# A change to a kernel

A Trainium2 kernel in raw Bass. Each change is traced through the code before it is run; then its result is given, and at the end why.

## The inputs

From the reference program:

~~~python
D_MODEL = 1024
BATCH = 1
SEQ = 256
DEPTH = 1
HEAD_DIM = 64
ATTN_HEADS = 8
ATTN_WIDTH = ATTN_HEADS * HEAD_DIM
ROPE_DIM = HEAD_DIM // 4
ROPE_THETA = 500000.0
DILATED_PATTERNS = ((128, 1), (512, 4), (2048, 16))
HG_HEADS = 4
HG_EXPAND = 128
HG_VDIM = 128
HG_KDIM = HG_HEADS * HG_EXPAND
HG_WIDTH = HG_HEADS * HG_VDIM
HG_CHUNK = 64
MIX_WIDTH = ATTN_WIDTH + HG_WIDTH
IN_SIZES = (ATTN_WIDTH, ATTN_WIDTH, ATTN_WIDTH, HG_KDIM, HG_KDIM, HG_WIDTH, HG_WIDTH)
IN_COLS = sum(IN_SIZES)
D_FF = 2816
EPS = 1e-6
NEG_INF = -1e30
DEPTH_2 = 2
CHUNK = 64
D_A = D_MODEL // 2
S5_H = 16
S5_G = D_A // S5_H
S5_P = 64
DT_MIN = 1e-3
DT_MAX = 1e-1
D_B = D_MODEL - D_A
POOL_WINDOWS = (2, 4, 8, 16)
POOL_GROUPS = len(POOL_WINDOWS)
POOL_C = D_B // POOL_GROUPS
SB_HEADS = 16
SB_HEAD_DIM = D_MODEL // SB_HEADS
SB_BLOCK = 128
N_EXPERTS = 16
N_EXPERT_GROUPS = 4
EXPERTS_PER_GROUP = N_EXPERTS // N_EXPERT_GROUPS
TOP_K = 2
D_EXPERT = 512
PLE_DIM = 256
LN_EPS = 1e-5
F32 = jnp.float32
def setup_inputs(seed=0):
    out = dict(first_inputs(seed))
    for name, value in second_inputs(seed + 1).items():
        if name != "x":
            out[name + "_2"] = value
    return out
def setup_inputs(seed=0):
    import zlib
    import numpy as np
    out = dict(_drawn_inputs(seed))
    spreads = {}
    factors = {'q_norm': 3.985,
     'k_norm': 4.227,
     's5_lambda_re_2': 64.0,
     's5_b_re_2': 3.438,
     'ffn2_norm': 3.438,
     's5_b_im_2': 6.584,
     's5_c_re_2': 2.778,
     's5_c_im_2': 3.234,
     'ln_ffn_g_2': 2.814,
     'ln_ffn_b_2': 2.954}
    for name, (base, spread) in spreads.items():
        noise = np.random.default_rng([zlib.crc32(name.encode()), seed]).standard_normal(out[name].shape)
        drawn = base * np.exp(spread * noise) if base else spread * noise
        out[name] = jnp.asarray(drawn.astype(out[name].dtype))
    for name, factor in factors.items():
        out[name] = (out[name] * factor).astype(out[name].dtype)
    return out
~~~

## The kernel

This version passes the check below. Parts that the changes do not touch are left out, as marked.

~~~python
from contextlib import ExitStack
import math
import numpy as np
import concourse.bass as bass
from concourse import mybir
from concourse.alu_op_type import AluOpType as ALU
F32 = mybir.dt.float32
I32 = mybir.dt.int32
F32R = mybir.dt.float32r
ACT = mybir.ActivationFunctionType
AX = mybir.AxisListType.X
T = 256
# ... lines 13 to 22 left out
PARAMS = [("n1", 8), ("nm", 8), ("n2", 8), ("lb", 8), ("hgn", 1), ("qn", 64), ("kn", 64), ("lre", 16),
          ("lim", 16), ("ldt", 16), ("sd", 4), ("ps", 4), ("rb", 16), ("rw", 128), ("bre", 512), ("bim", 512)]
CONSTS = [("ident", 128), ("ones", 128), ("tri", 128), ("strict", 128), ("neg", 128), ("abias", 384),
# ... lines 26 to 32 left out
class Op:
    def __init__(self, eng, fn, after):
        self.eng, self.fn, self.after = eng, fn, after
# ... lines 36 to 43 left out
class Queues:
    ENGINES = ("pe", "act", "dve", "pool")
    def __init__(self):
        self.main = {e: [] for e in self.ENGINES + ("sp",)}
        self.q = self.main
    def put(self, eng, fn, *after):
# ... lines 50 to 58 left out
        op = Op(eng, fn, flat)
        (self.main if eng == "sp" else self.q)[eng].append(op)
# ... lines 61 to 83 left out
    def number(self, sems):
        for eng, ops in self.main.items():
            n = 0
            def count(ops, n):
                for op in ops:
                    if op.sem is None and op.wanted:
                        n += 1
                        op.sem, op.value = sems[eng], n
                return n
            for op in ops:
                if isinstance(op, Arms):
                    each = [count(arm[eng], n) for arm in op.arms]
                    n = max(each)
                    op.pads[eng] = [(sems[eng], m, n - m) for m in each]
                    op.ends[eng].sem, op.ends[eng].value = sems[eng], n
                else:
                    n = count([op], n)
    def emit(self, eng, handle):
# ... lines 102 to 124 left out
        def arm(op, which, seen):
            run(op.arms[which][eng], seen)
            sem, at, pad = op.pads[eng][which]
# ... lines 128 to 130 left out
        run(self.main[eng], {})
def build(nc, a):
    Q = Queues()
    ctx = ExitStack()
    with ctx:
# ... lines 136 to 148 left out
        XN = sb("XN", 2048)
# ... lines 150 to 154 left out
        PR = sb("PR", pn)
        CO = sb("CO", cn)
        SM = sb("SM", 640)
        flag = sb("flag", 16, I32)[:, 0:1]
        rwh, rwl = sb("rwh", 128, F32R), sb("rwl", 128, F32R)
        identr, twin = sb("identr", 128, F32R), sb("twin", 128)
        ident2 = twin[:, 0:64]
# ... lines 162 to 185 left out
        def par(name, lo=0, n=None):
            o, w = po[name]
            return PR[:, o + lo:o + lo + (w - lo if n is None else n)]
        def con(name, lo=0, n=None):
            o, w = co[name]
            return CO[:, o + lo:o + lo + (w - lo if n is None else n)]
        ident = con("ident")
        X3 = Xs[:, :].rearrange("p (t d) -> p t d", t=2)
        XN3 = XN[:, :].rearrange("p (t d) -> p t d", t=2)
        XT3 = [x.rearrange("p (k t) -> p k t", k=8) for x in (XTh, XTl)]
        small_at = [0]
        def small(n):
            at = small_at[0]
            small_at[0] += n
            assert small_at[0] <= 640
            return SM[:, at:at + n]
        def pe(fn, *after):
            return Q.put("pe", fn, *after)
        def act(fn, *after):
            return Q.put("act", fn, *after)
        def dve(fn, *after):
            return Q.put("dve", fn, *after)
        def pool(fn, *after):
            return Q.put("pool", fn, *after)
        n_misc = [0]
        def load(dst, src, *after, eng="act"):
            n_misc[0] += 1
            return Q.fixed(Q.put(eng, lambda e: e.dma_start(dst, src), *after), sem(f"d_m{n_misc[0]}"), 16, 16)
# ... lines 214 to 228 left out
        def queue_loads():
            for n, src in enumerate(plan):
# ... lines 231 to 235 left out
                op = Q.put("sp", lambda e, dst=dst, src=src: e.dma_start(dst, src), free if n >= RAW else None)
# ... lines 237 to 239 left out
        def split_block():
# ... lines 241 to 244 left out
            c = act(lambda e: e.copy(h, x), loaded[n], used.get(n - SPLIT))
# ... lines 246 to 248 left out
            for eng, lo, hi in ((dve, 0, cut), (pool, cut, cols)):
                if lo < hi:
                    o = eng(lambda e, f=slice(lo, hi): e.tensor_tensor(l[:, f], x[:, f], h[:, f].bitcast(F32),
                                                                       ALU.subtract), c)
                    split_done[n].append(Q.fixed(o, lo_sem[n % SPLIT], 2 * (n // SPLIT + 1), 2 if cut == cols else 1))
        def pump(more=0):
            while state["split"] < min(len(plan), state["use"] + ahead[0] + more) and (
                    state["split"] < SPLIT or state["split"] - SPLIT in used):
                split_block()
        class Block:
            def __init__(self, src):
                self.n = state["use"]
                state["use"] += 1
                assert plan[self.n].tensor.name == src.tensor.name and plan[self.n].offset == src.offset
                pump()
                assert self.n < state["split"]
                s, cols = self.n % SPLIT * SCOLS, src.shape[-1]
                self.ap = whi[:, s:s + cols], wlo[:, s:s + cols]
                self.here = split_done[self.n]
            def done(self, op):
                used[self.n] = Q.fixed(op, used_sem[self.n % SPLIT], self.n // SPLIT + 1)
            def view(self, **kw):
                (k, v), = kw.items()
                return [x.rearrange(f"p ({k} n) -> p {k} n", **{k: v}) for x in self.ap]
        bank_read = [[] for _ in range(8)]
        turn, held = [0], set()
        def bank(first=0):
            turn[0] += 1
            b = first + turn[0] % (8 - first)
            if b in held:
                return bank(first)
            w = bank_read[b]
            bank_read[b] = []
            return b, w
        def mm(e, out, l, r, start, stop, **kw):
            return e.matmul(out, l, r, start=start, stop=stop, **kw)
        def mm3(e, out, l, r, start, stop):
            mm(e, out, l[0], r[0], start, False)
            mm(e, out, l[0], r[1], False, False)
            return mm(e, out, l[1], r[0], False, stop)
        def both(x, f):
            return [f(y) for y in x]
        def split2(dst, src, ready, free=None, scale=None):
            h, l = dst
            if scale is None:
                c = act(lambda e: e.copy(h, src), ready, free)
# ... lines 295 to 307 stand in the diff
            out = []
            for kp in range(4):
                b, w = bank()
                P = banks[b]
                def go(e, kp=kp, P=P):
                    for k in range(2):
                        for t in range(2):
                            i = e.transpose(P[:, k * 256 + t * 128:k * 256 + t * 128 + 128],
                                            src3[:, t, (2 * kp + k) * 128:(2 * kp + k + 1) * 128], ident)
                    return i
                t = pe(go, w, src_ready, l_con)
                if weight is None:
                    r = split2([x[:, kp * 512:kp * 512 + 512] for x in (XTh, XTl)], P[:, :], t, xt_read)
                else:
                    for k in range(2):
                        i = 2 * kp + k
                        r = split2(both(XT3, lambda x: x[:, i, :]), P[:, k * 256:k * 256 + 256], [t, r] if k else t,
# ... lines 325 to 331 stand in the diff
            for t in range(2):
                s1 = dve(lambda e, t=t: e.tensor_tensor_reduce(XN3[:, t, :], X3[:, t, :], X3[:, t, :], 1.0, 0.0,
                                                               ALU.mult, ALU.add, ss[:, t:t + 1]), x_ready, xn_free)
            s2 = dve(lambda e: e.tensor_scalar(rs, ss, 1.0 / D, 1e-6, ALU.mult, ALU.add), s1)
            s3 = act(lambda e: e.activation(rs, rs, ACT.Sqrt), s2)
            s4 = dve(lambda e: e.reciprocal(rs, rs), s3)
            for t in range(2):
                ready.append(dve(lambda e, t=t: e.tensor_scalar(XN3[:, t, :], X3[:, t, :], rs[:, t:t + 1], None,
                                                                ALU.mult), s4))
            return transposes(XN3, ready, weight, xt_read)
        hs_read, hf_read = [None] * 4, [None] * 4
        def ffn(w13, w2, groups, xt_ready, gates=None, lag=1, HT=(HTh, HTl), first_read=None):
            acc_free = [x for b in range(4) for x in bank_read[b]]
            total = 2 * groups
            slots = 2 * lag + 2
            hTs = both(HT, lambda x: x.rearrange("p (s t) -> p s t", s=slots))
            ht_read = [first_read] * slots
            ready = {}
            def down(g):
                blk = Block(w2[g])
                W = blk.view(c=2)
                def go(e):
                    for c in range(2):
                        n = 2 * g + c
                        for t in range(2):
                            for h in range(2):
                                i = mm3(e, banks[2 * t + h][:, :],
                                        both(hTs, lambda x: x[:, n % slots, t * 128:t * 128 + 128]),
                                        both(W, lambda x: x[:, c, h * 512:h * 512 + 512]), n == 0, n == total - 1)
                    return i
                d = pe(go, ready[2 * g], ready[2 * g + 1], blk.here, acc_free if g == 0 else None)
                blk.done(d)
                ht_read[2 * g % slots] = ht_read[(2 * g + 1) % slots] = d
                return d
            for g in range(groups):
                for c in range(2):
                    n = 2 * g + c
                    blk = Block(w13[n])
                    b, w = bank(4)
                    P = banks[b]
                    def up(e, W=both(blk.ap, lambda x: x.rearrange("p (k c f) -> p k c f", k=8, c=2)), P=P):
                        for half in range(2):
                            for k in range(8):
                                i = mm3(e, P[:, half * 256:half * 256 + 256], both(W, lambda x: x[:, k, half, :]),
                                        both(XT3, lambda x: x[:, k, :]), k == 0, k == 7)
# ... lines 377 to 389 left out
                    ready[n] = hf_read[s] = split2(both(hTs, lambda x: x[:, n % slots, :]), hf, m, ht_read[n % slots])
                    pump()
                if g >= lag:
                    down(g - lag)
                    pump()
            for g in range(groups - lag, groups):
                d = down(g)
                pump()
            return d
        def add_acc(scale_x, scale_acc, ready, x_ready=None):
            out = []
            for b in range(4):
                x = X3[:, b // 2, (b % 2) * 512:(b % 2) * 512 + 512]
# ... lines 403 to 411 left out
        def down_proj(src, lhs3, ready, first=0, kcount=8, between=None):
            free = [x for b in range(first, first + 4) for x in bank_read[b]]
            for g in range(kcount // 2):
                blk = Block(src[g])
                def go(e, g=g, W=blk.view(c=2)):
                    for c in range(2):
                        k = 2 * g + c
                        for t in range(2):
                            for h in range(2):
                                i = mm3(e, banks[first + 2 * t + h][:, :],
                                        both(lhs3, lambda x: x[:, k, t * 128:t * 128 + 128]),
                                        both(W, lambda x: x[:, c, h * 512:h * 512 + 512]), k == 0, k == kcount - 1)
# ... lines 424 to 427 left out
                pump()
# ... lines 429 to 431 left out
        def proj_T(src, rhs3, ready, evac, kcount=8):
            for g in range(src.shape[0]):
# ... lines 434 to 436 left out
                def go(e, W=blk.view(k=kcount), P=P):
                    for c in range(2):
                        for k in range(kcount):
                            i = mm3(e, P[:, c * 256:c * 256 + 256], both(W, lambda x: x[:, k, c * 128:c * 128 + 128]),
                                    both(rhs3, lambda x: x[:, k, :]), k == 0, k == kcount - 1)
# ... lines 442 to 445 left out
                pump()
            return d
        def proj_tok(src, ready, evac):
# ... lines 449 to 451 left out
            for half in range(2):
                blk = Block(src[half])
                W = blk.view(k=4)
                for t, b in ((0, b0), (1, b1)):
                    def go(e, half=half, t=t, b=b, W=W):
                        for k in range(4):
                            i = mm3(e, banks[b][:, :], both(XT3, lambda x: x[:, 4 * half + k, t * 128:t * 128 + 128]),
                                    both(W, lambda x: x[:, k, :]), half == 0 and k == 0, half == 1 and k == 3)
# ... lines 460 to 462 left out
                pump()
# ... lines 464 to 466 left out
        mag = small(16)
        CS4 = CS.rearrange("p (j c t) -> p j c t", j=16, c=2)
        CM3 = [CM[:, 512 * i:512 * i + 512].rearrange("p (j h) -> p j h", j=16) for i in range(3)]
        def tables(free):
            lre, lim, ldt = par("lre"), par("lim"), par("ldt")
            dt_, ang, kk, rr, sn, sh, cs, den, t1, t2, t3, t4, fre, fim = (small(16) for _ in range(14))
            cn, sn2 = small(16), small(16)
            o = act(lambda e: e.activation(dt_, ldt, ACT.Exp), l_par, free)
            o = dve(lambda e: e.tensor_tensor(t1, lre, dt_, ALU.mult), o)
            o_mag = act(lambda e: e.activation(mag, t1, ACT.Exp), o)
            o = dve(lambda e: e.tensor_tensor(ang, lim, dt_, ALU.mult), o)
            o = dve(lambda e: e.tensor_scalar(kk, ang, 1.0 / TWO_PI, MAGIC, ALU.mult, ALU.add), o)
            o = dve(lambda e: e.tensor_scalar(kk, kk, MAGIC, None, ALU.subtract), o)
# ... lines 480 to 482 left out
            o1 = act(lambda e: e.activation(sn, rr, ACT.Sin), o)
# ... lines 484 to 488 left out
            o = dve(lambda e: e.tensor_tensor(t2, mag, sn, ALU.mult), o, o1)
# ... lines 490 to 492 left out
            o = dve(lambda e: e.reciprocal(den, den), o)
            o = dve(lambda e: e.tensor_tensor(fre, t1, lre, ALU.mult), o)
            o = dve(lambda e: e.tensor_tensor(t3, t2, lim, ALU.mult), o)
            o = dve(lambda e: e.tensor_tensor(fre, fre, t3, ALU.add), o)
            o = dve(lambda e: e.tensor_tensor(fre, fre, den, ALU.mult), o)
            o = dve(lambda e: e.tensor_tensor(fim, t2, lre, ALU.mult), o)
            o = dve(lambda e: e.tensor_tensor(t3, t1, lim, ALU.mult), o)
            o = dve(lambda e: e.tensor_tensor(fim, fim, t3, ALU.subtract), o)
            o_f = dve(lambda e: e.tensor_tensor(fim, fim, den, ALU.mult), o)
            craw = [CM3[0], CM3[1]]
            l_c = load(CM[:, 0:1024], a["s5c"], free)
            ctmp, ctm2 = (TMP[:, 512 * i:512 * i + 512].rearrange("p (j h) -> p j h", j=16) for i in range(2))
            def bc(x, n):
                return x.unsqueeze(2).to_broadcast([128, 16, n])
            o = pool(lambda e: e.tensor_tensor(ctmp, craw[0], bc(fre, 32), ALU.mult), o_f, l_c, free)
            o = pool(lambda e: e.tensor_tensor(ctm2, craw[1], bc(fim, 32), ALU.mult))
            o = pool(lambda e: e.tensor_tensor(CM3[2], craw[0], bc(fim, 32), ALU.mult), o)
            o = pool(lambda e: e.tensor_tensor(CM3[0], ctmp, ctm2, ALU.subtract), o)
            o = pool(lambda e: e.tensor_tensor(ctmp, craw[1], bc(fre, 32), ALU.mult), o)
            o = pool(lambda e: e.tensor_tensor(CM3[2], CM3[2], ctmp, ALU.add), o)
            o = pool(lambda e: e.tensor_scalar(CM3[2], CM3[2], -1.0, 0.0, ALU.mult, ALU.add), o)
            o_cm = pool(lambda e: e.tensor_scalar(CM3[1], CM3[0], -1.0, 0.0, ALU.mult, ALU.add), o)
            o = pool(lambda e: e.memset(CS4[:, :, 0, 0:1], 1.0), free)
            o = pool(lambda e: e.memset(CS4[:, :, 1, 0:1], 0.0))
            cur = [pool(lambda e: e.tensor_copy(cn, cs), o_e1), pool(lambda e: e.tensor_copy(sn2, sn), o1), o, o_cm]
            n = 1
            while n < T:
                step = min(16, 1024 // n)
                for j in range(0, 16, step):
                    J = slice(j, j + step)
                    c0, s0 = CS4[:, J, 0, 0:n], CS4[:, J, 1, 0:n]
                    c1, s1 = CS4[:, J, 0, n:2 * n], CS4[:, J, 1, n:2 * n]
                    A, B = (TMP[:, 1024 * i:1024 * i + step * n].rearrange("p (j t) -> p j t", j=step) for i in range(2))
                    cb, sb_ = (x[:, J].unsqueeze(2).to_broadcast([128, step, n]) for x in (cn, sn2))
                    def tt(out, x, y, op, *after):
                        return pool(lambda e: e.tensor_tensor(out, x, y, op), *after)
                    p = tt(A, c0, cb, ALU.mult, cur)
                    p = tt(B, s0, sb_, ALU.mult)
                    p = tt(c1, A, B, ALU.subtract, p)
                    p = tt(A, s0, cb, ALU.mult, p)
                    p = tt(B, c0, sb_, ALU.mult, p)
                    p6 = tt(s1, A, B, ALU.add, p)
                    cur = cur + [p6]
                q1 = pool(lambda e: e.tensor_tensor(t3, cn, cn, ALU.mult), o_f, p6)
                q2 = pool(lambda e: e.tensor_tensor(t4, sn2, sn2, ALU.mult), q1)
                q3 = pool(lambda e: e.tensor_tensor(sn2, sn2, cn, ALU.mult), q2)
                q4 = pool(lambda e: e.tensor_tensor(cn, t3, t4, ALU.subtract), q3)
                q5 = pool(lambda e: e.tensor_scalar(sn2, sn2, 2.0, 0.0, ALU.mult, ALU.add), q4)
# ... lines 541 to 557 stand in the diff
        plan_all(a["ab_in"])
        plan.append(a["pool_w"])
        plan.append(a["w_glu"])
        plan_all(a["ab_out"])
        for i in range(2):
            if i:
                plan_all(a["sb_v"][0], a["sb_v"][1])
                for g in range(4):
                    plan.extend([a["sb_q"][g], a["sb_k"][g]])
                plan_all(a["sb_out"])
            plan_all(a["ple_gate"][i])
            plan.append(a["p"][i])
            plan_all(a["ple_proj"][i])
            first = len(plan)
            plan_ffn(a["moe_w13"][i], a["moe_w2"][i], 32, 2)
            shared.update(range(first, len(plan)))
# ... lines 574 to 579 stand in the diff
        carve = phase()
        F, Gt, G, E1, E2 = (carve(1024) for _ in range(5))
        qk = [carve(1024), carve(1024)]
        V, HI, SHG = carve(1024), carve(1024), carve(1024)
        qkT = [carve(1024), carve(1024)]
        attS, ksT = G, F
        prev = carve(1536)
        NP = 3
        PB = [carve(384) for _ in range(NP)]
        PT = [carve(384) for _ in range(NP)]
        rope_t = PT[NP - 1]
        f_done = []
        def evac_f(g, P, d):
            r = act(lambda e: e.activation(F[:, g * 512:g * 512 + 512], P[:, :], ACT.Sigmoid), d)
            f_done.append(r)
            return [r]
        proj_T(a["w_hf"], XT3, xt, evac_f)
        fg = []
        for h in range(4):
            fh = F[:, h * 256:h * 256 + 256]
            fg.append(dve(lambda e, fh=fh, h=h: e.tensor_scalar(fh, fh, lb1[:, h:h + 1], lbs[:, h:h + 1], ALU.mult,
                                                                ALU.add), f_done[h // 2], lb_ready))
        lg = act(lambda e: e.activation(Gt, F, ACT.Ln), fg)
        kd = dve(lambda e: e.tensor_scalar(F, F, -1.0, 1.0, ALU.mult, ALU.add), lg)
        for h in range(4):
            sl = slice(h * 256, h * 256 + 256)
            sc = dve(lambda e, sl=sl: e.tensor_tensor_scan(G[:, sl], con("seg"), Gt[:, sl], 0.0, ALU.mult, ALU.add),
                     lg, l_con)
        G16 = G.rearrange("p (c t) -> p c t", t=64)
        Gt16 = Gt.rearrange("p (c t) -> p c t", t=64)
        gl = G16[:, :, 63:64]
        df = dve(lambda e: e.tensor_tensor(Gt16, gl.to_broadcast([128, 16, 64]), G16, ALU.subtract), sc)
        e1 = act(lambda e: e.activation(E1, G, ACT.Exp), sc)
        e2 = act(lambda e: e.activation(E2, G, ACT.Exp, scale=-1.0), sc)
        dec = small(16)
        e3 = act(lambda e: e.activation(dec.unsqueeze(2), gl, ACT.Exp), sc)
        e4 = act(lambda e: e.activation(Gt, Gt, ACT.Exp), df)
        k_dec = dve(lambda e: e.tensor_tensor(E2, E2, F, ALU.mult), e2, kd)
        k_st = dve(lambda e: e.tensor_tensor(Gt, Gt, F, ALU.mult), e4)
        z_att = pool(lambda e: e.memset(attS, 0.0), e1, e2, e3, df)
        q_dec = []
        def evac_q(g, P, d):
            s = E1[:, g * 512:g * 512 + 512]
            r = dve(lambda e: e.tensor_tensor(s, s, P[:, :], ALU.mult), d, e1)
            q_dec.append(r)
            return [r]
        proj_T(a["w_hq"], XT3, None, evac_q)
        norm_w = [par("qn"), par("kn")]
        hss = [small(16), small(16)]
        att_ready = [[], []]
        cosv = con("cos").rearrange("p (t i) -> p t i", t=2)
        sinv = con("sin").rearrange("p (t i) -> p t i", t=2)
        rope_free = [None]
        for i in range(2):
            q4 = qk[i].rearrange("p (t h d) -> p t h d", t=2, h=8)
            hs3 = hss[i].rearrange("p (t h) -> p t h", t=2)
            def evac(t, P, d, i=i, q4=q4, hs3=hs3):
# ... lines 637 to 641 left out
                s = dve(lambda e: e.reciprocal(hs3[:, t, :], hs3[:, t, :]), s)
# ... lines 643 to 654 left out
                r = pool(lambda e: e.tensor_tensor(x1, R[0], R[1], ALU.subtract), r)
# ... lines 656 to 680 left out
        hgm = con("hgm").bitcast(I32)
        att_done, ks_done = [], []
        for h in range(4):
            b, w = bank()
            P = banks[b]
            def go(e, h=h, P=P):
# ... lines 687 to 689 left out
                for t in range(2):
                    i = e.transpose(P[:, 256 + t * 128:384 + t * 128], Kst[:, h, t * 128:t * 128 + 128], ident)
# ... lines 692 to 698 left out
            k = act(lambda e, h=h, P=P: e.copy(ksT[:, h * 256:h * 256 + 256], P[:, 256:512]), rd[-1])
# ... lines 700 to 702 left out
        for c in range(3):
# ... lines 704 to 712 left out
            if c == 0:
                s = act(lambda e, P=P: e.copy(prev[:, 0:512], P[:, :]), t)
# ... lines 715 to 722 left out
        rss = small(8)
# ... lines 724 to 744 left out
        s_r = dve(lambda e: e.reciprocal(rss, rss), s)
# ... lines 746 to 756 left out
        def rec_transposes():
            for hp in range(2):
                b, w = bank()
                P = banks[b]
                def go(e, hp=hp, P=P):
                    for k in range(2):
                        for t in range(2):
                            h = 2 * hp + k
                            i = e.transpose(P[:, k * 256 + t * 128:k * 256 + t * 128 + 128],
                                            XN3[:, t, h * 128:h * 128 + 128], ident)
                    return i
                t = pe(go, w, rec_done)
                r = split2([x[:, (4 + 2 * hp) * 256:(6 + 2 * hp) * 256] for x in (XTh, XTl)], P[:, :], t, p_last,
                           par("hgn"))
# ... lines 771 to 774 left out
        for i in range(2):
            q3 = qk[i].rearrange("p (t d) -> p t d", t=2)
            for gp in range(2):
                b, w = bank()
                P = banks[b]
                def go(e, q3=q3, gp=gp, P=P):
                    for k in range(2):
                        for t in range(2):
                            g = 2 * gp + k
                            i = e.transpose(P[:, k * 256 + t * 128:k * 256 + t * 128 + 128],
                                            q3[:, t, g * 128:g * 128 + 128], ident)
                    return i
                t = pe(go, w, att_ready[i])
                r = act(lambda e, i=i, gp=gp, P=P: e.copy(qkT[i][:, gp * 512:gp * 512 + 512], P[:, :]), t)
# ... lines 789 to 791 left out
        abias = con("abias")
        nmax, aden = small(16), small(16)
        pb_free, pt_free = [None] * NP, [None] * NP
        heads = []
        def scores(h):
# ... lines 797 to 811 left out
            x0 = act(lambda e: e.activation(p[:, 0:128], p[:, 0:128], ACT.Exp, bias=nmax[:, 2 * h:2 * h + 1],
                                            accum_out=aden[:, 2 * h:2 * h + 1]), m0)
            x1 = act(lambda e: e.activation(p[:, 128:384], p[:, 128:384], ACT.Exp, bias=nmax[:, 2 * h + 1:2 * h + 2],
                                            accum_out=aden[:, 2 * h + 1:2 * h + 2]), m1)
            s = dve(lambda e: e.reciprocal(aden[:, 2 * h:2 * h + 2], aden[:, 2 * h:2 * h + 2]), x0, x1)
# ... lines 817 to 820 left out
        def turn_p(h, ready):
# ... lines 822 to 824 left out
            def go(e):
                for j in range(3):
                    i = e.transpose(P[:, j * 128:j * 128 + 128], p[:, j * 128:j * 128 + 128], ident)
# ... lines 828 to 830 left out
            r = act(lambda e: e.copy(PT[h % NP], P[:, 0:384]), t, pt_free[h % NP])
# ... lines 832 to 834 left out
        def pv(h, ready):
# ... lines 836 to 839 left out
            o_ = slice((h % 2) * 64, (h % 2) * 64 + 64)
            hv = slice(h * 64, h * 64 + 64)
            p = PT[h % NP]
            def go(e):
                mm(e, P[o_, 0:128], V3[:, 0, hv], p[:, 0:128], True, True)
                mm(e, P[o_, 128:256], V3[:, 0, hv], p[:, 128:256], True, False)
                return mm(e, P[o_, 128:256], V3[:, 1, hv], p[:, 256:384], False, True)
            t = pe(go, w if h % 2 == 0 else None, ready, keep["v"])
            pt_free[h % NP] = t
            if h % 2:
                r = split2(both(XT3, lambda x: x[:, h // 2, :]), P[:, 0:256], t, p_last)
                bank_read[b] = [r]
                mix_ready.append(r)
        sc_r, tp_r = {}, {}
        for i in range(8 + 2):
            if i < 8:
                sc_r[i] = scores(i)
            if 1 <= i <= 8:
                tp_r[i - 1] = turn_p(i - 1, sc_r[i - 1])
            if i >= 2:
                pv(i - 2, tp_r[i - 2])
            if i == 3:
                rec_transposes()
        d = down_proj(a["w_out"], XT3, mix_ready)
        x_ready = add_acc(None, 1.0, d)
        tables_ready = tables(x_ready)
        xt = rms_transpose(x_ready, par("n2"), None, None)
        d = ffn(a["ffn2_w13"], a["ffn2_w2"], 11, xt)
        x_ready = add_acc(None, 0.5, d)
        GB = XN
        bst = small(24)
        mv = small(4)
        rstd = small(2)
        def layer_norm(i, x_ready, xn_free):
            l_g = load(GB[:, 0:1024], a["ln_g"][i].partition_broadcast(128), xn_free)
            l_b = load(GB[:, 1024:2048], a["ln_b"][i].partition_broadcast(128), xn_free)
            st = bst.rearrange("p (t h s) -> p t h s", t=2, h=2)
            mv2 = mv.rearrange("p (t s) -> p t s", t=2)
            for t in range(2):
                for h in range(2):
                    s = dve(lambda e, t=t, h=h: e.bn_stats(st[:, t, h, :], X3[:, t, h * 512:h * 512 + 512]),
                            x_ready)
            for t in range(2):
                s_ = dve(lambda e, t=t: e.bn_aggr(mv2[:, t, :], st[:, t, :, :]), s)
            s = dve(lambda e: e.tensor_scalar(rstd, mv2[:, :, 1], 1e-5, None, ALU.add), s_)
# ... lines 885 to 896 stand in the diff
            uT, vT = XN[:, 0:1024], XN[:, 1024:2048]
            yh, yl = carve(1024, F32R), carve(1024, F32R)
            ygs = [x.rearrange("p (k t) -> p k t", k=4) for x in (yh, yl)]
            NB = 3
            at0 = carve.at[0]
            BU, PA, PBB, WW = ([carve(512), carve(512)] for _ in range(4))
            for n, x in enumerate((BU, PA, PBB, WW)):
                x.append(place(f"scan{n}", xt_at + 512 * n + (1024 if n > 1 else 0), 512))
            pa, pb_ = (place(f"pool_sum{i}", rest + at0 - 2048 + 1024 * i, 1024) for i in range(2))
            sg = place("glu", rest + at0, 1024)
            ZZ, P1, P2 = PA, PBB, BU
            yg = vT
            uT3 = uT.rearrange("p (k t) -> p k t", k=4)
            vT3 = vT.rearrange("p (k t) -> p k t", k=4)
            yg3 = yg.rearrange("p (k t) -> p k t", k=4)
            got = {}
            def project(half):
                def evac(g, P, d):
                    dst = (uT, vT)[half][:, g * 512:g * 512 + 512]
                    got[2 * half + g] = act(lambda e: e.copy(dst, P[:, :]), d)
                    return [got[2 * half + g]]
                return proj_T(a["ab_in"][2 * half:2 * half + 2], XT3, xt if half == 0 else None, evac)
            low, pool_done = [], []
            def windows():
                pb4 = [x.rearrange("p (k t) -> p k t", k=4) for x in (pa, pb_)]
                src, ready = vT3, [got[2], got[3]]
                level = []
                for l in range(4):
                    s, dst = 1 << l, pb4[l % 2]
                    c1 = dve(lambda e, l=l, s=s, dst=dst, src=src: e.tensor_copy(dst[:, l:, 0:s], src[:, l:, 0:s]), ready)
                    c2 = dve(lambda e, l=l, s=s, dst=dst, src=src: e.tensor_tensor(
                        dst[:, l:, s:], src[:, l:, s:], src[:, l:, 0:T - s], ALU.add))
                    m1 = dve(lambda e, l=l, dst=dst: e.tensor_tensor(
                        dst[:, l, 0:16], dst[:, l, 0:16], con("invc", 16 * l, 16), ALU.mult), c2)
                    m2 = dve(lambda e, l=l, dst=dst: e.tensor_scalar(
                        dst[:, l, 16:], dst[:, l, 16:], 0.5 ** (l + 1), None, ALU.mult))
                    m3 = dve(lambda e, l=l, dst=dst: e.tensor_tensor(yg3[:, l, :], dst[:, l, :], vT3[:, l, :],
                                                                      ALU.subtract), m2)
                    level.append(m3)
                    src, ready = dst, [m3]
                low.append(split2((yh, yl), vT, level))
            def mix_windows():
                blk = Block(a["pool_w"])
                pw = blk.view(k=4)
                for gp in range(2):
                    b, w = bank()
                    P = banks[b]
                    def go(e, gp=gp, P=P):
                        for k in range(2):
                            g = 2 * gp + k
                            i = mm3(e, P[:, k * 256:k * 256 + 256], both(pw, lambda x: x[:, g, :]),
                                    both(ygs, lambda x: x[:, g, :]), True, True)
                        return i
                    t = pe(go, w, blk.here, low)
                    for k in range(2):
                        g = 2 * gp + k
                        r = split2(both(XT3, lambda x: x[:, 4 + g, :]), P[:, k * 256:k * 256 + 256], [t, r] if k else t,
                                   p_last, par("ps", g, 1))
# ... lines 955 to 957 left out
                pump()
            bre = par("bre").rearrange("p (q n) -> p q n", q=4)
            bim = par("bim").rearrange("p (q n) -> p q n", q=4)
# ... lines 961 to 964 left out
            def first(j, p_last=None):
# ... lines 966 to 976 left out
                cp = act(lambda e: e.copy(bu, P[:, :]), t, f.get("pe"), p_last)
# ... lines 978 to 985 left out
                w2 = dve(lambda e: e.tensor_tensor(ww[:, 256:512], pB[:, 0:256], pB[:, 256:512], ALU.subtract),
# ... lines 987 to 995 left out
            def second(j, ready):
# ... lines 997 to 1011 left out
                if j % 4 == 3:
                    held.discard(b)
                    s = dve(lambda e: e.scalar_tensor_tensor(yg3[:, q, :], uT3[:, q, :], par("sd", q, 1), P[:, 0:256],
# ... lines 1015 to 1017 left out
                    yg_done.append(split2(both(ygs, lambda x: x[:, q, :]), yg3[:, q, :], s))
# ... lines 1019 to 1032 left out
            for mp in range(2):
                b, w = bank()
                P = banks[b]
                def go(e, mp=mp, P=P):
                    for c in range(2):
                        m = 2 * mp + c
                        for k in range(4):
                            i = mm3(e, P[:, c * 256:c * 256 + 256], both(wg, lambda x: x[:, k, m * 128:m * 128 + 128]),
                                    both(ygs, lambda x: x[:, k, :]), k == 0, k == 3)
# ... lines 1042 to 1048 left out
                cat_done.append(split2([x[:, mp * 512:mp * 512 + 512] for x in (XTh, XTl)], dst, s))
            blk.done(t)
            pump()
            return down_proj(a["ab_out"], XT3, cat_done), cat_done
        def stick_breaking(xt):
# ... lines 1054 to 1059 left out
            OT3 = both(OT, lambda x: x.rearrange("p (k t) -> p k t", k=8))
            V3 = V.rearrange("p (t d) -> p t d", t=2)
            v_ready, qk_ready = [], {}
            for h in range(2):
                def evac_v(t, P, d, h=h):
                    r = act(lambda e: e.copy(V3[:, t, h * 512:h * 512 + 512], P[:, :]), d)
# ... lines 1066 to 1068 left out
            tri, ones = con("tri"), con("ones")
            strict2 = con("strict").unsqueeze(1).to_broadcast([128, 2, 128])
            neg2 = con("neg").unsqueeze(1).to_broadcast([128, 2, 128])
            def diag(x):
                return x[:, 0:384].rearrange("p (c t) -> p c t", c=3)[:, 0:3:2, :]
            def project(g):
# ... lines 1075 to 1080 left out
                proj_T(a["sb_q"][g:g + 1], XT3, None, evac_q)
                proj_T(a["sb_k"][g:g + 1], XT3, None, evac_k)
            z_free, l_free, l_ready, w_ready, o_ready = {}, {}, {}, {}, {}
            def scores(g):
# ... lines 1085 to 1099 left out
                for h in heads:
                    es[h] = act(lambda e, h=h: e.activation(LL[h % 8], LL[h % 8], ACT.Exp, scale=-1.0), es[h])
# ... lines 1102 to 1109 left out
            def sums(g, first=0):
                for h in range(4 * g, 4 * g + 4):
# ... lines 1112 to 1119 left out
                    s = dve(lambda e, z=z, P=P: e.tensor_tensor(z, z, P[:, 0:384], ALU.subtract), t)
                    bank_read[b] = [s]
                    w_ready[h] = pool(lambda e, z=z: e.tensor_tensor(diag(z), diag(z), neg2, ALU.add), s)
            def weights(g):
                for h in range(4 * g, 4 * g + 4):
                    w_ready[h] = act(lambda e, h=h: e.activation(ZS[h % 12], ZS[h % 12], ACT.Exp), w_ready[h])
            def values(g, first=0):
                o_ready[g] = []
                for hp in range(2 * g, 2 * g + 2):
# ... lines 1129 to 1138 left out
                    r = split2(both(OT3, lambda x: x[:, hp, :]), P[:, 0:256], t)
# ... lines 1140 to 1155 left out
        sco, sel, rank, mask, gat = (small(32) for _ in range(5))
        gsc, grk = small(8), small(8)
        slot_gate, own_gate = small(16), small(16)
        gah, gal = gsplit[:, 0:32], gsplit[:, 32:64]
        wsum = small(2)
        low = con("lower").rearrange("p (i j) -> p i j", i=4)
        def router(xt):
# ... lines 1163 to 1166 left out
            rw2 = both((rwh, rwl), lambda x: x.rearrange("p (k e) -> p k e", k=8))
            def go(e):
                for t in range(2):
                    for k in range(8):
                        i = mm3(e, P[:, t * 16:t * 16 + 16], both(XT3, lambda x: x[:, k, t * 128:t * 128 + 128]),
                                both(rw2, lambda x: x[:, k, :]), k == 0, k == 7)
                return i
            t = pe(go, w, xt, rw_ready)
# ... lines 1175 to 1179 left out
            s = dve(lambda e: e.tensor_tensor(sel3, sc3, par("rb").unsqueeze(1).to_broadcast([128, 2, 16]), ALU.add), s)
# ... lines 1181 to 1203 left out
            s = dve(lambda e: e.reciprocal(wsum, wsum), s)
            s = dve(lambda e: e.tensor_tensor(g3, g3, wsum.unsqueeze(2).to_broadcast([128, 2, 16]), ALU.mult), s)
            o = act(lambda e: e.copy(gah, gat), s)
            return s, dve(lambda e: e.tensor_tensor(gal, gat, gah.bitcast(F32), ALU.subtract), o)
        def places(i, gates_ready):
# ... lines 1209 to 1212 left out
            def go(e):
                mm(e, P[:, 0:16], con("strict"), mask2[:, 0, :], True, True)
                mm(e, P[:, 16:32], con("ones"), mask2[:, 0, :], True, False)
                mm(e, P[:, 16:32], con("strict"), mask2[:, 1, :], False, True)
                for t in range(2):
                    j = mm(e, P[:, 32:48], con("ones"), mask2[:, t, :], t == 0, t == 1)
# ... lines 1219 to 1226 left out
            iota = con("iota").unsqueeze(1).to_broadcast([128, 16, 64])
# ... lines 1228 to 1232 left out
            pd = [eng(lambda e, t=t, copy=copy: copy(e)(PD5[:, t, :, :, :], P4[:, t, :, :].bitcast(F32).unsqueeze(2)
                                                        .to_broadcast([128, 16, 2, 64])), oh[t])
                  for t, eng, copy in ((0, act, lambda e: e.copy), (1, dve, lambda e: e.tensor_copy))]
            return flag_ready, Pm, PD, oh, pd
        def dense_experts(i, xt, gates_ready, before):
# ... lines 1238 to 1244 left out
            def go(e):
                for t in range(2):
                    i = e.transpose(P[0:16, t * 128:t * 128 + 128], g3[:, t, :], ident)
# ... lines 1248 to 1252 left out
            for ep in range(8):
                b, w = bank(4)
                P = banks[b]
                def go(e, ep=ep, P=P):
                    for k in range(2):
                        x = 2 * ep + k
                        i = mm(e, P[:, k * 256:k * 256 + 256], ident[0:16, x:x + 1].to_broadcast([16, 128]),
# ... lines 1260 to 1262 left out
                r = act(lambda e, ep=ep, P=P: e.copy(GG[:, 512 * ep:512 * ep + 512], P[:, :]), t, before)
# ... lines 1264 to 1267 left out
        def sparse_experts(i, gates_ready, x_split, tables, ple_done):
# ... lines 1269 to 1280 left out
            X2 = both(x_split[0], lambda x: x.rearrange("p (t d) -> p t d", t=2))
# ... lines 1282 to 1291 left out
            def gathered(p, ks, P, ready):
                src = P.rearrange("p (k r n) -> p k r n", r=2, n=64)
                dst = [XG5[p % 2][:, ks[0]:ks[-1] + 1, :, x, :] for x in range(2)]
                c = act(lambda e: e.copy(dst[0], src), ready)
                return c, lambda *after: xg_ready.setdefault(p, []).append(dve(lambda e: e.tensor_tensor(
                    dst[1], src, dst[0].bitcast(F32), ALU.subtract), c, *after))
# ... lines 1298 to 1306 left out
            for q in range(8):
                b, w = bank(4)
                def go(e, q=q, P=banks[b]):
                    for k in range(2):
                        for t in range(2):
                            j = mm(e, P[:, k * 256 + t * 128:k * 256 + t * 128 + 128], PD3[:, t, 2 * q + k, :], identr,
                                   True, True)
                    return j
                t = pe(go, w, pd, ident_split)
                dst = SG[:, q * 512:q * 512 + 512]
                if q % 2:
                    c = act(lambda e, dst=dst, P=banks[b]: e.copy(dst, P[:, :]), t, ple_done)
# ... lines 1319 to 1322 left out
            def gates(b):
# ... lines 1324 to 1336 left out
                t = pe(lambda e: mm(e, P[:, 128:144], twin, own_gate, True, True), o, id2_ready)
# ... lines 1338 to 1356 left out
            def fold(g, copied):
# ... lines 1358 to 1367 left out
                f = pe(go, copied, id2_ready)
# ... lines 1369 to 1375 left out
                h_ready[g] = split2((parts[:, 0, :, :], parts[:, 1, :, :]), x.rearrange("p (c n) -> p c n", c=2), m)
# ... lines 1377 to 1379 left out
            def down(g):
# ... lines 1381 to 1392 left out
                if g % 2:
                    x = g // 2
                    y_ready.append([split2([y[:, h * 512:h * 512 + 512] for y in Y], banks[4 + h][:, :], d,
# ... lines 1396 to 1406 left out
            for g in range(34):
# ... lines 1408 to 1415 left out
                if g < 32:
                    u = up(g, 1, None)
                    copied[g] = act(lambda e, g=g: e.copy(S[g % 2], banks[6 + g % 2][:, :]), u)
# ... lines 1419 to 1423 left out
            pump(SPLIT)
        def ple_term(i, ple, xt, between):
            d1 = down_proj(a["ple_gate"][i], XT3, xt, 0, between={0: between})
# ... lines 1427 to 1430 left out
            for b in range(4):
# ... lines 1432 to 1436 left out
                x = X3[:, b // 2, (b % 2) * 512:(b % 2) * 512 + 512]
                out.append(dve(lambda e, x=x, dst=dst: e.scalar_tensor_tensor(x, x, ALPHA, dst, ALU.mult, ALU.add), m))
            bp.done(m)
            pump()
            return out
        def experts(i, xt, gates_ready, x_split, tables, ple_done):
# ... lines 1443 to 1459 left out
            pump(SPLIT)
# ... lines 1461 to 1465 left out
        for i in range(2):
            xt = transposes(X3, x_ready, None, None)
# ... lines 1468 to 1474 left out
            xt = transposes(X3, x_ready, None, None)
# ... lines 1476 to 1478 left out
            x_split = (XNr, XL), split2((XNr, XL), Xs, x_ready)
# ... lines 1480 to 1486 left out
        Q.fixed(Q.put("sp", lambda e: e.dma_start(a["out"], X3), x_ready), s_out, 16, 16)
# ... lines 1488 to 1490 left out
        def _(e):
            Q.emit("sp", e)
# ... lines 1493 to 1505 left out
def _constants():
# ... lines 1507 to 1509 left out
    c["ident"] = np.eye(128, dtype=f)
# ... lines 1511 to 1530 left out
def _layout(inp):
# ... lines 1532 to 1544 left out
    p = {"n1": colpart(x["ffn1_norm"], 8), "nm": colpart(x["mix_norm"], 8), "n2": colpart(x["ffn2_norm"], 8),
         "lb": x["hg_lb_logits"].reshape(2, 4, 128).transpose(2, 0, 1).reshape(128, 8),
# ... lines 1547 to 1553 left out
         "rw": x["router_w_2"].reshape(8, 128, 16).transpose(1, 0, 2).reshape(128, 128)}
# ... lines 1555 to 1560 left out
    o["params"] = np.concatenate([p[n].reshape(128, w) for n, w in PARAMS], axis=1)
# ... lines 1562 to 1569 left out
    o["consts"] = _constants()
# ... lines 1571 to 1607 left out
~~~

## The check

Each version is built for the chip and then run in the instruction-level simulator with its race detector on. The run must end, and the outputs must be finite and agree with the reference within bounds. A version can fail by a data race, a semaphore race, a deadlock, NaN or inf, wrong values, a read of memory that it has not written, or a refusal by the build. The simulator fills memory that was never written with NaN and refuses most reads of bytes that still belong to an earlier tile. The race detector takes semaphore waits and drains, with what follows from them, as order. Queue order serves between TensorE's matmuls and transposes, except in the row-tile case below; on another engine it does not order a compute instruction's write after an earlier compute instruction's read, whatever the distance. It also counts as data races, when nothing orders them, two engines on one PSUM bank and 32-partition quadrant, reads included; two matmuls from different row tiles of one tiling mode into one bank and quadrant; and two Pool instructions in which different Q7 cores both read or both write the same 16 partitions, the cores being counted from each operand's start partition. A wait on an engine's compute instruction covers its earlier compute instructions. Most reads of SBUF or PSUM bytes last written under another tensor's name are refused, padding included.

## Change 1, to the kernel above

~~~diff
--- before.py
+++ after.py
@@ -295,13 +295,9 @@
                 return dve(lambda e: e.tensor_tensor(l, src, h.bitcast(F32), ALU.subtract), c)
             c = act(lambda e: e.activation(h, src, ACT.Copy, scale=scale), ready, free)
             return dve(lambda e: e.scalar_tensor_tensor(l, src, scale, h.bitcast(F32), ALU.mult, ALU.subtract), c)
-        l_x = load(X3, a["x"])
-        l_par = load(PR[:, :], a["params"])
-        l_con = load(CO[:, :], a["consts"])
-        rw_ready = split2((rwh, rwl), par("rw"), l_par)
-        ident_split = act(lambda e: e.copy(identr, ident), l_con)
-        id2_ready = [dve(lambda e, x=x: e.tensor_tensor(x, con("ident", 0, 64), con("ident", 64, 64), ALU.add), l_con)
-                     for x in (twin[:, 0:64], twin[:, 64:128])]
+        l_x = load(X3, a["x"], eng="sp")
+        l_con = load(CO[:, :], a["consts"], eng="sp")
+        l_par = load(PR[:, :], a["params"], eng="sp")
         rs = small(2)
         ss = small(2)
         def transposes(src3, src_ready, weight, xt_read):
@@ -325,7 +321,7 @@
                                    xt_read, weight[:, i:i + 1])
                 out.append(r)
                 bank_read[b] = [r]
-                pump()
+            pump()
             return out
         def rms_transpose(x_ready, weight, xn_free, xt_read):
             ready = []
@@ -541,17 +537,6 @@
                 cur = [q5, p6]
                 n *= 2
             return cur
-        lbv = par("lb").rearrange("p (i h) -> p i h", i=2)
-        lm, l0, l1, lb1, lbs = small(4), small(4), small(4), small(4), small(4)
-        o = dve(lambda e: e.tensor_tensor(lm, lbv[:, 0, :], lbv[:, 1, :], ALU.max), l_par)
-        o0 = dve(lambda e: e.tensor_tensor(l0, lbv[:, 0, :], lm, ALU.subtract), o)
-        o1 = dve(lambda e: e.tensor_tensor(l1, lbv[:, 1, :], lm, ALU.subtract), o)
-        o = act(lambda e: e.activation(l0, l0, ACT.Exp), o0)
-        o = act(lambda e: e.activation(l1, l1, ACT.Exp), o1)
-        o = dve(lambda e: e.tensor_tensor(l1, l0, l1, ALU.add), o)
-        o = dve(lambda e: e.reciprocal(l1, l1), o)
-        o = dve(lambda e: e.tensor_tensor(lbs, l0, l1, ALU.mult), o)
-        lb_ready = dve(lambda e: e.tensor_scalar(lb1, lbs, -1.0, 1.0, ALU.mult, ALU.add), o)
         plan_ffn(a["ffn1_w13"], a["ffn1_w2"], 11)
         plan_all(a["w_hf"], a["w_hq"], *(a["w_tok"][i] for i in range(5)), a["w_out"])
         plan_ffn(a["ffn2_w13"], a["ffn2_w2"], 11)
@@ -574,6 +559,21 @@
         queue_loads()
         x_ready = [l_x]
         xt = rms_transpose(x_ready, par("n1"), None, None)
+        rw_ready = split2((rwh, rwl), par("rw"), l_par)
+        ident_split = act(lambda e: e.copy(identr, ident), l_con)
+        id2_ready = [dve(lambda e, x=x: e.tensor_tensor(x, con("ident", 0, 64), con("ident", 64, 64), ALU.add), l_con)
+                     for x in (twin[:, 0:64], twin[:, 64:128])]
+        lbv = par("lb").rearrange("p (i h) -> p i h", i=2)
+        lm, l0, l1, lb1, lbs = small(4), small(4), small(4), small(4), small(4)
+        o = dve(lambda e: e.tensor_tensor(lm, lbv[:, 0, :], lbv[:, 1, :], ALU.max), l_par)
+        o0 = dve(lambda e: e.tensor_tensor(l0, lbv[:, 0, :], lm, ALU.subtract), o)
+        o1 = dve(lambda e: e.tensor_tensor(l1, lbv[:, 1, :], lm, ALU.subtract), o)
+        o = act(lambda e: e.activation(l0, l0, ACT.Exp), o0)
+        o = act(lambda e: e.activation(l1, l1, ACT.Exp), o1)
+        o = dve(lambda e: e.tensor_tensor(l1, l0, l1, ALU.add), o)
+        o = dve(lambda e: e.reciprocal(l1, l1), o)
+        o = dve(lambda e: e.tensor_tensor(lbs, l0, l1, ALU.mult), o)
+        lb_ready = dve(lambda e: e.tensor_scalar(lb1, lbs, -1.0, 1.0, ALU.mult, ALU.add), o)
         d = ffn(a["ffn1_w13"], a["ffn1_w2"], 11, xt)
         x_ready = add_acc(None, 0.5, d)
         xt = rms_transpose(x_ready, par("nm"), xt, None)
@@ -885,12 +885,12 @@
             s = act(lambda e: e.activation(rstd, rstd, ACT.Sqrt), s)
             s = dve(lambda e: e.reciprocal(rstd, rstd), s)
             out = []
-            for t in range(2):
+            for t, eng in ((0, pool), (1, dve)):
                 n_ = dve(lambda e, t=t: e.tensor_scalar(X3[:, t, :], X3[:, t, :], mv2[:, t, 0:1], rstd[:, t:t + 1],
                                                         ALU.subtract, ALU.mult), s)
                 m_ = dve(lambda e, t=t: e.tensor_tensor(X3[:, t, :], X3[:, t, :], GB[:, 0:1024], ALU.mult), n_, l_g)
-                out.append(pool(lambda e, t=t: e.tensor_tensor(X3[:, t, :], X3[:, t, :], GB[:, 1024:2048], ALU.add),
-                                m_, l_b))
+                out.append(eng(lambda e, t=t: e.tensor_tensor(X3[:, t, :], X3[:, t, :], GB[:, 1024:2048], ALU.add),
+                               m_, l_b))
             return out
         def state_space(xt):
             carve = phase(FB)
~~~

### Trace

1. Hunks in order.
   - Hunk 1: the loads of X, PARAMS and CONSTS move to `eng="sp"`, in the order x, consts, params. The blocks for `rw_ready`, `ident_split` and `id2_ready` are removed here. Touched: `Xs`, `CO`, `PR`, semaphores `d_m1` to `d_m3`, `rwh`, `rwl`, `identr`, `twin`.
   - Hunk 2: `pump()` in `transposes` leaves the `kp` loop and runs once after it. Touched: the `split`/`used` order.
   - Hunk 3: the `lb` block is removed before `plan_ffn`. Touched: `lm, l0, l1, lb1, lbs` in `SM`.
   - Hunk 4: both removed groups come back after `xt = rms_transpose(x_ready, par("n1"), None, None)`.
   - Hunk 5: in `layer_norm` the last add runs on pool for t=0 and on dve for t=1. Touched: `X3`, `GB`.

2. Waits that went away with the removed blocks. Before, `rw_ready = split2((rwh, rwl), par("rw"), l_par)` put an ACT copy waiting on `l_par` at the head of the ACT compute work. Its DVE subtract waited on that copy. `lm` on DVE also waited on `l_par`, and the `l0` and `l1` exps followed from it. So both ACT and DVE had passed an `l_par` wait before the first `rms_transpose`. `ident_split` and `id2_ready` did the same for `l_con`. The readers of `PR` and `CO` inside the first `rms_transpose` must now carry their own waits.

3. Readers of `CO` there. The transposes read `ident`, and `t = pe(go, w, src_ready, l_con)` names `l_con` itself. That read is covered.

4. Readers of `X3` there. The `s1` reduces wait on `x_ready`, which is `[l_x]`. The later scale into `XN3` waits on `s4`, after `s1`. X is covered.

5. Readers of `PR` there. `weight` is `par("n1")`, which is columns 0 to 7 of `PR`. For kp=0, k=0 the call is `split2(both(XT3, ...), P[:, 0:256], t, xt_read, weight[:, 0:1])`. With a scale it becomes `act(lambda e: e.activation(h, src, ACT.Copy, scale=scale), ready, free)`. Here `ready` is `t` and `free` is `xt_read`, which is None. The DVE partner `scalar_tensor_tensor(l, src, scale, ...)` waits only on `c`. Neither names `l_par`. The question is whether `t` carries it.

6. What `t` follows from: bank waits `w` (empty lists at first), `src_ready` and `l_con`. `src_ready` is the two DVE scales, after `s4`, then the ACT Sqrt `s3`, `s2` and `s1`, then `l_x`. Nothing in that chain waits on `d_m3`, the semaphore of the params load.

7. Does the SP queue give the order? The params DMA is issued third, after the consts DMA, so a wait on `l_con` concerns an earlier transfer. The Trainium skill's DMA page (DMA: Bandwidth & Descriptors) says that completion is not FIFO per issuing engine, and that only the full semaphore count shows that the data has landed. So `l_x` and `l_con` say nothing about `PR`.

8. Could an earlier ACT or DVE operation have met `l_par`? The code between the loads and the call is printed for the most part: `tables` is only defined there and is called much later, the plan lines append to lists, and `queue_loads()` puts work on SP. `split_block` puts ACT copies waiting on `loaded[n]`, but it runs from `pump()`. Hunk 2 moves that pump behind all four `kp` trips, so no weight wait stands on ACT before these reads either. A few lines (214 to 228, 563 on) are left out; the printed ones show no `l_par` wait.

9. The remaining trips, kp=1 (i=2, 3) to kp=3 (i=6, 7), read `PR[:, 2]` to `PR[:, 7]` in the same way. The first ordered wait on `l_par` is now the `rw` split, placed after the whole call. All eight ACT reads and eight DVE reads of `n1` are unordered with the params DMA's write.

10. Would the value be wrong too? `PARAMS` sums to 1385 columns, about 709 KB over 128 partitions, roughly 2 µs at the port rate. After `l_x` the first split needs two 1024-element fp32 reduces of over 1 µs each, a Sqrt with a table load near 2.7 µs, a reciprocal, two scales and the transposes. The params data may well have landed by then, so a read of unwritten `PR` is possible but less likely. The race does not depend on that timing.

11. The moved small tiles. `rs` and `ss` keep their own columns, and `lm` to `lbs` take 20 columns later instead of before; the sum is unchanged. `lb_ready` is read by `fg` after ffn1, `rw_ready` in `router`, and `id2_ready` and `ident_split` in `sparse_experts`: all are assigned before those calls.

12. The pump move. With kp=0..3 unpumped, ffn's first `Block(w13[0])` calls `pump()` itself before `assert self.n < state["split"]`. The single pump at the end of `transposes` has already filled up to `ahead[0]`. No split waits on a later use through this change, so no cycle appears.

13. `layer_norm`: for t=1 the DVE add waits on `m_` and `l_b`, with both inputs in SBUF and legal. For t=0 the Pool add waits on `m_` and `l_b` and touches `X3[:, 0, :]`, while DVE works on `X3[:, 1, :]`. `GB[:, 1024:2048]` is only read by both. `out` holds both operations and goes back to the caller. How the caller frees `XN` is not printed.

14. Weighing. The only fault found is step 5: the ACT `activation` in the first `split2` with a weight reads `PR` with no path from `l_par`. It is present on every schedule as an unordered pair and comes early in the run. An unwritten read would need the params to land late, so it ranks below. The forecast is a data race on `PR` between the params DMA and the first scaled split.

Verdict before the run: it fails with a data race (chance of passing: 5 in 100).

### Result

The version failed with a data race.

~~~text
RaceCondition: Single-core race (core 0)
READ(PR_57) without proper synchronization with prior op WRITE(PR_57) that updates d_m3 to 16, but this READ only waited on d_m3 >= 0. The prior op is SDMA packets on HWDGE queue of SP (qSPDynamicHW) engines 0,1,2,3,4,5,6,7,8,9,10,11,12,13,14,15 (#2 on engine 0).
Prior Instruction I-185 :  SP DMACopy out=[dt.float32@PR_57_set:[[1385, 128], [1, 1385]]] in=[dt.float32@in_params_set:[[1385, 128], [1, 1385]]] queue=qSPDynamicHW mode=Copy oob_is_err=True cce_op=AluOpType.bypass single_packet=False ant_dge_precooked=True  update:S[d_m3]+=16
Current Instruction I-18271 : ACT Activation wait:S[e_pe]>=1 out=[dt.float32r@XTh_55_set:[[2048, 128], [1, 256]]] in=[dt.float32@pb1_set:[[512, 128], [1, 256]], 0, dt.float32@PR_57_set:[[1385, 128], [1, 1]], 0] func=ActivationFunctionType.Copy  update:S[e_act]++1
~~~

## Trying a fix

Step 5 of the trace found it: I-18271, the first scaled ACT split into XTh_55, waits only on e_pe>=1 and reads PR_57, while I-185 writes it towards d_m3 16. The repair must put l_par before the scaled splits; their ACT half carries it to DVE.

~~~diff
--- before.py
+++ after.py
@@ -318,5 +318,6 @@
                     for k in range(2):
                         i = 2 * kp + k
-                        r = split2(both(XT3, lambda x: x[:, i, :]), P[:, k * 256:k * 256 + 256], [t, r] if k else t,
+                        r = split2(both(XT3, lambda x: x[:, i, :]), P[:, k * 256:k * 256 + 256],
+                                   [t, r] if k else [t, l_par],
                                    xt_read, weight[:, i:i + 1])
                 out.append(r)
~~~

Every kp now has an l_par wait on its first ACT activation. The k=1 activation follows through r, and each DVE half waits on its own ACT half, so all n1 reads are ordered. The params DMA waits on no compute, so no cycle arises. The moved blocks keep their own waits, and both halves of layer_norm return their last add. The left-out callers could still hide a second fault, but this is less likely. Chance of passing: 90 in 100.

The patched version passed the check.

The run confirms that the check now finds no unordered read of `PR` and nothing behind it; the patched version was not run on a chip. The patch cures the fault. It gives up no part of the change: the transposes stay free of the params load, and of the work in that call the scaled splits alone name it. The pass covers the moved `pump()` and the `layer_norm` split only together with the rest, so neither is proven alone. The printed code shows no other read of `PR` that lacks a path from `l_par`.

## Why change 1 failed

The deciding rule is that a read of bytes loaded on SP needs a path from the full count of that load's own semaphore, where nothing ahead of the read has waited for a later SP load. It comes from the check's race detector, and the Trainium skill's page "DMA: Bandwidth & Descriptors" agrees. Before the change, the ACT copy of the `rw` split, placed ahead of the call, gave ACT that wait. A chip is exposed too: nothing holds the read back, though the long work before it makes stale scales unlikely (not run).

The trace in hindsight. The forecast was right. Step 5 decided it, with steps 2 and 6 holding. One step is false in a detail: step 8 says "A few lines (214 to 228, 563 on) are left out", but the plan lines from there on are printed and the rest up to the `rms_transpose` call stands in the diff; other gaps before the call lie elsewhere, such as inside `queue_loads` and `split_block`. The result settles the open point of step 8: no unseen `l_par` wait orders ACT before the read. It does not settle the timing guess of step 10. The `layer_norm` split of step 13 is unchanged in the patched version, which passed.

To carry over. When early setup operations are moved behind a call, list the DMA waits that they gave each engine, and check that every later reader of the loaded tensor, scale operands included, names that load or follows one that does.
